# A change to a kernel

A Trainium2 kernel in Tile for eight cores. Each change is traced through the code before it is run; then its result is given, and at the end why.

## The inputs

From the reference program:

~~~python
D_MODEL = 2048
BATCH = 1
SEQ = 256
DEPTH = 1
DEC_BATCH = 1
DEC_SEQ = 256
PAST_LEN = 128
GRID_W = 64
NA_HEADS = 8
NA_HEAD_DIM = 128
NA_WIN_H = 8
NA_WIN_W = 16
MLA_HEADS = 8
Q_LORA = 512
KV_LORA = 512
NOPE_DIM = 128
ROPE_DIM = 64
V_DIM = 128
ROPE_BASE = 10000.0
Q_BLOCK = 128
N_EXPERTS = 16
EC_CAPACITY = 2
EXPERT_FF = 1024
EPS = 1e-6
NA_WIDTH = NA_HEADS * NA_HEAD_DIM
MLA_WIDTH = MLA_HEADS * V_DIM
MIX_WIDTH = NA_WIDTH + MLA_WIDTH
QK_DIM = NOPE_DIM + ROPE_DIM
P_TOTAL = 3 * NA_WIDTH + Q_LORA + KV_LORA + ROPE_DIM
SPLITS = (NA_WIDTH, 2 * NA_WIDTH, 3 * NA_WIDTH, 3 * NA_WIDTH + Q_LORA, 3 * NA_WIDTH + Q_LORA + KV_LORA)
kernel_name = 'hymba_na_mla_expert_choice_encoder'
_drawn_inputs = setup_float32
def setup_float32(seed: int = 0) -> dict:
    key = jax.random.key(0)
    ks = jax.random.split(key, 24)
    f32 = jnp.float32
    L = DEPTH
    def nrm(k, shape, fan_in):
        return jax.random.normal(k, shape, f32) * (fan_in ** -0.5)
    def gain(k, shape):
        return 1.0 + 0.05 * jax.random.normal(k, shape, f32)
    return {
        'x_prompt': jax.random.normal(ks[0], (BATCH, SEQ, D_MODEL), f32),
        'x_sample': jax.random.normal(ks[1], (DEC_BATCH, DEC_SEQ, D_MODEL), f32),
        'norm1_g': gain(ks[2], (L, D_MODEL)),
        'w_in': nrm(ks[3], (L, D_MODEL, P_TOTAL), D_MODEL),
        'na_q_norm': gain(ks[4], (L, NA_HEAD_DIM)),
        'na_k_norm': gain(ks[5], (L, NA_HEAD_DIM)),
        'na_rpb': 0.02 * jax.random.normal(ks[6], (L, NA_HEADS, 2 * NA_WIN_H - 1, 2 * NA_WIN_W - 1), f32),
        'q_a_norm': gain(ks[7], (L, Q_LORA)),
        'w_q_up': nrm(ks[8], (L, Q_LORA, MLA_HEADS * QK_DIM), Q_LORA),
        'kv_a_norm': gain(ks[9], (L, KV_LORA)),
        'w_kv_up': nrm(ks[10], (L, KV_LORA, MLA_HEADS * (NOPE_DIM + V_DIM)), KV_LORA),
        'mla_qn_norm': gain(ks[11], (L, NOPE_DIM)),
        'mla_qr_norm': gain(ks[12], (L, ROPE_DIM)),
        'mla_kn_norm': gain(ks[13], (L, NOPE_DIM)),
        'mla_kr_norm': gain(ks[14], (L, ROPE_DIM)),
        'na_out_norm': gain(ks[15], (L, NA_WIDTH)),
        'mla_out_norm': gain(ks[16], (L, MLA_WIDTH)),
        'w_out': nrm(ks[17], (L, MIX_WIDTH, D_MODEL), MIX_WIDTH),
        'norm2_g': gain(ks[18], (L, D_MODEL)),
        'w_router': nrm(ks[19], (L, D_MODEL, N_EXPERTS), D_MODEL),
        'w_gate': nrm(ks[20], (L, N_EXPERTS, D_MODEL, EXPERT_FF), D_MODEL),
        'w_up': nrm(ks[21], (L, N_EXPERTS, D_MODEL, EXPERT_FF), D_MODEL),
        'w_down': nrm(ks[22], (L, N_EXPERTS, EXPERT_FF, D_MODEL), EXPERT_FF),
    }
def setup_float32(seed=0):
    import zlib
    import numpy as np
    out = dict(_drawn_inputs(seed))
    spreads = {}
    factors = {'na_rpb': 3.702,
     'mla_qr_norm': 3.684,
     'mla_kr_norm': 3.103,
     'mla_qn_norm': 4.958,
     'mla_kn_norm': 4.629,
     'norm2_g': 2.785}
    for name, (base, spread) in spreads.items():
        noise = np.random.default_rng([zlib.crc32(name.encode()), seed]).standard_normal(out[name].shape)
        drawn = base * np.exp(spread * noise) if base else spread * noise
        out[name] = __import__('jax').numpy.asarray(drawn.astype(out[name].dtype))
    for name, factor in factors.items():
        out[name] = (out[name] * factor).astype(out[name].dtype)
    return out
def setup_inputs():
    return {k: jnp.asarray(v).astype(jnp.bfloat16) for k, v in setup_float32(0).items()}
~~~

## The kernel

This version passes the check below. Parts that the changes do not touch are left out, as marked.

~~~python
import numpy as np
from concourse import bass, mybir
CORES = ("core_a", "core_b", "hbm")
F32 = mybir.dt.float32
BF = mybir.dt.bfloat16
F16 = mybir.dt.float16
ACT = mybir.ActivationFunctionType
ALU = mybir.AluOpType
# ... lines 9 to 16 stand in the diff
        "q_a_norm": (None, ("core_b", "hbm")),
        "kv_a_norm": (None, ("core_b", "hbm")),
        "w_q_up": (None, None, CORES),
        "w_kv_up": (None, None, CORES),
        "na_out_norm": (None, CORES),
        "mla_out_norm": (None, CORES),
        "w_out": (None, None, CORES),
        "w_gate": (None, CORES, None, None),
        "w_up": (None, CORES, None, None),
        "w_down": (None, CORES, None, None),
    }
def _tables():
    i = np.arange(256)
    inv = (1.0 / (np.float32(10000.0) ** (np.arange(16, dtype=np.float32) / np.float32(16)))).astype(np.float32)
    ar = (i // 64).astype(np.float32)[:, None] * inv
    ac = (i % 64).astype(np.float32)[:, None] * inv
    tab = np.zeros((128, 256), np.float32)
    for d in range(64):
        a = ar if d < 32 else ac
        j = d % 16
        tab[d] = np.cos(a[:, j])
        tab[64 + d] = np.sin(a[:, j]) * (-1.0 if d % 32 < 16 else 1.0)
# ... lines 39 to 41 left out
    slot = (np.arange(128) % 32 + 1).astype(np.float32)[:, None]
# ... lines 43 to 50 left out
def kernel(tc, ins, outs):
    nc = tc.nc
    pid = nc.partition_id()
    tab, eye, dup, rsum, slot, erep = _tables()
    erep_t = erep
    iota = np.tile(np.arange(1, 33, dtype=np.float32)[None], (128, 1))
    half8 = np.zeros((128, 2), np.float32)
    half8[:4, 0] = 1 / 512.0
    half8[4:8, 1] = 1 / 512.0
    d_eye = nc.inline_tensor(eye, name="c_eye")
    cst = np.concatenate([tab, dup, rsum, slot, iota, half8], axis=1)
    d_cst = nc.inline_tensor(np.ascontiguousarray(cst), name="c_cst")
    d_erep = nc.inline_tensor(erep_t, name="c_erep")
    own = np.zeros((8, 128, 72), np.float32)
    for c in range(8):
        own[c, :, 0] = float(c >= 4)
        own[c, :, 1:65] = tab[:, (c % 4) * 64:(c % 4) * 64 + 64]
        for sx in range(2):
            for e in range(2):
                own[c, sx * 32 + 2 * c + e, 65 + sx * 2 + e] = 1.0
    d_own = nc.inline_tensor(own.reshape(8 * 128, 72), name="c_own")
# ... lines 72 to 86 stand in the diff
            S.activation(out=out, in_=in_, func=ACT.Ln, scale=scale, bias=bias)
# ... lines 88 to 97 stand in the diff
        S.dma_start(out=gr[0:16], in_=ins["norm1_g"][0].rearrange("(k p) -> k p", p=128))
        G.dma_start(out=eyef[:], in_=d_eye[:, :])
        nc.sync.dma_start(out=wl[:], in_=win[:, :, bass.ds(pid * 128 + 3072, 128)])
        for s, k in enumerate(("x_prompt", "x_sample")):
            xv = ins[k][0].rearrange("(t p) d -> p t d", p=128)
            for t in range(2):
                nc.sync.dma_start(out=x[:, 2 * s + t], in_=xv[:, t])
        eyeb = sb.tile([128, 128], BF, name="eyeb")
        V.tensor_copy(out=eyeb[:], in_=eyef[:])
        eyeh = sb.tile([128, 128], F16, name="eyeh")
        V.tensor_copy(out=eyeh[:], in_=eyef[:])
        S.dma_start(out=gr[40:41], in_=ins["q_a_norm"][0:1, :])
        S.dma_start(out=gr[41:42], in_=ins["kv_a_norm"][0:1, :])
        owt = sb.tile([128, 72], F32, name="owt")
        G.dma_start(out=owt[:], in_=d_own[bass.ds(pid * 128, 128), :])
        cstt = sb.tile([128, 435], F32, name="cstt")
        G.dma_start(out=cstt[:], in_=d_cst[:, :])
        flg, tabo = owt[:, 0:1], owt[:, 1:65]
        esel = owt[0:48, 65:69].rearrange("p (s e) -> p s e", s=2)
        tabt, dupt, rsumt = cstt[:, 0:256], cstt[:, 256:384], cstt[:, 384:400]
        slott, iotat, half8t = cstt[:, 400:401], cstt[:, 401:433], cstt[0:8, 433:435]
        nc.sync.dma_start(out=wpe[:], in_=win[:, :, 4096:4160])
        for i in range(3):
            nc.sync.dma_start(out=wqkv[:, i], in_=win[:, :, bass.ds(pid * 128 + 1024 * i, 128)])
        for r, n in ((32, "na_q_norm"), (33, "na_k_norm"), (34, "mla_qn_norm"), (35, "mla_kn_norm"),
                     (38, "na_out_norm"), (39, "mla_out_norm")):
            G.dma_start(out=gr[r:r + 1], in_=ins[n][0:1, :])
        for r, n in ((36, "mla_qr_norm"), (37, "mla_kr_norm")):
            G.dma_start(out=gr[r:r + 1, 0:64], in_=ins[n][0:1, :])
            src = ins[n][0:1, :].rearrange("o (a b c) -> o a b c", a=2, b=2)
            dst = gr[r:r + 1, 64:128].rearrange("o (a b c) -> o a b c", a=2, b=2)
# ... lines 129 to 139 stand in the diff
        V.memset(onesb[:], 1.0)
        onesf = sb.tile([128, 128], F32, name="onesf")
        V.memset(onesf[:], 1.0)
        chunks = []
        wge = [ins["w_gate"][0, e].rearrange("(k p) f -> p k f", p=128) for e in range(2)]
        wue = [ins["w_up"][0, e].rearrange("(k p) f -> p k f", p=128) for e in range(2)]
        wde = [ins["w_down"][0, e].rearrange("(k p) f -> p k f", p=128) for e in range(2)]
        order = [(src[e][:, kq * 2:kq * 2 + 2]) for kq in range(8) for src in (wge, wue) for e in range(2)]
# ... lines 148 to 162 stand in the diff
        T.transpose(p[:], gr[0:16], eyeb[:16, :16])
# ... lines 164 to 179 stand in the diff
                for kk in range(8):
                    T.transpose(p[:, kk], x[:, t, (k + kk) * 128:(k + kk + 1) * 128], eyeb[:])
                if k == 0 and t < 3:
                    S.copy(out=xT[:, k:k + 8, t * 128:(t + 1) * 128], in_=p[:])
                else:
# ... lines 185 to 191 stand in the diff
        for w in (lhi, llo):
            for k in range(16):
                mm(lat_ps[:], lhsT=w[:, k], rhs=xT[:, k], start=n == 0, stop=n == 31)
                n += 1
        p = ps((128, 48), BF)
        T.transpose(p[:], gr[:], eyeb[:48, :48])
        V.tensor_copy(out=gc[:], in_=p[:])
        gl = sb.tile([128, 1], F32, name="gl")
        V.tensor_tensor(out=gl[:], in0=gc[:, 41:42], in1=gc[:, 40:41], op=ALU.subtract)
        V.scalar_tensor_tensor(out=gl[:], in0=gl[:], scalar=flg, in1=gc[:, 40:41], op0=ALU.mult, op1=ALU.add)
        tq = sb.tile([128, 256], F32, name="tq")
        V.tensor_scalar(out=tq[:], in0=tabt, scalar1=gc[:, 36:37], scalar2=None, op0=ALU.mult)
# ... lines 204 to 214 stand in the diff
        for t in (phi, plo):
            tv = t[:].rearrange("p k (h a b c) -> p k h a b c", h=2, a=2, b=2)
            for b in range(2):
                for a in range(2):
                    G.tensor_copy(out=tv[:, :, 1, a, b], in_=tv[:, :, 0, a, 1 - b])
        gw = wqkv[:].bitcast(F16)
        for i in range(3):
            G.tensor_tensor(out=gw[:, i], in0=wqkv[:, i], in1=g1b, op=ALU.mult)
        ms1 = sb.tile([128, 4], F32, name="ms1")
        V.tensor_scalar(out=ms1[:], in0=ssq[:], scalar1=1.0 / 2048, scalar2=EPS, op0=ALU.mult, op1=ALU.add)
        r1 = sb.tile([128, 4], F32, name="r1")
        rsq(r1[:], ms1[:])
# ... lines 227 to 249 stand in the diff
        for w in (phi, plo):
            for k in range(16):
                mm(kp[:], lhsT=w[:, k], rhs=xTo[:, k], start=n == 0, stop=n == 31)
                n += 1
        kpt = wk.tile([128, 64], F32, name="kpt", tag="s1")
        V.tensor_tensor(out=kpt[:], in0=kp[:], in1=tk[:], op=ALU.mult)
        kps = wk.tile([64, 64], F32, name="kps", tag="s2")
        S.activation(out=kps[:], in_=kp[0:64], func=ACT.Square, scale=0.125)
        kd = ps((128, 64))
        mm(kd[:], lhsT=dupt, rhs=kpt[:], start=True, stop=True)
        km = ps((128, 64))
        mm(km[:], lhsT=onesf[0:64, :], rhs=kps[:], start=True, stop=False)
        mm(km[:], lhsT=onesb[0:1, :], rhs=eps1o[:], start=False, stop=True)
# ... lines 263 to 302 stand in the diff
            return rr
        qk = []
        for i in range(2):
# ... lines 306 to 315 stand in the diff
                mm(pv[:, t], lhsT=xT[:, k, t * 128:(t + 1) * 128], rhs=gw[:, 2, k], start=k == 0, stop=k == 15)
        for t in range(4):
            S.activation(out=vna[:, t], in_=pv[:, t], func=ACT.Copy, scale=r1[:, t:t + 1])
# ... lines 319 to 333 stand in the diff
                        S.activation(out=e[:], in_=sc[:], func=ACT.Exp, bias=nm[:], accum_out=sm[:])
                    else:
                        V.tensor_reduce(out=nm[:], in_=sp[:], axis=AX.X, op=ALU.max, negate=True)
                        V.tensor_scalar(out=nm[:], in0=nm[:], scalar1=scale, scalar2=None, op0=ALU.mult)
                        S.activation(out=e[:], in_=sp[:], func=ACT.Exp, bias=nm[:], scale=scale, accum_out=sm[:])
                    V.reciprocal(out=sm[:], in_=sm[:])
                    V.tensor_scalar(out=e[:], in0=e[:], scalar1=sm[:], scalar2=None, op0=ALU.mult)
                    tp = ps((128, 2, 128), F16)
                    for kt in range(2):
                        T.transpose(tp[:, kt], e[:, kt * 128:(kt + 1) * 128], eyeh[:])
                    V.tensor_copy(out=pT[:, :, q], in_=tp[:])
# ... lines 345 to 375 stand in the diff
        mm(Dk[:], lhsT=onesb[0:1, 0:1], rhs=eps1[:], start=False, stop=True)
        epsk = sb.tile([1, 512], BF, name="epsk")
        V.tensor_scalar(out=epsk[:], in0=Dk[:], scalar1=EPS, scalar2=None, op0=ALU.mult)
        Dv = ps((128, 4))
        for t in range(4):
            mm(Dv[:, t:t + 1], lhsT=lss[:, t * 128:(t + 1) * 128], rhs=half8t[:, 1:2], start=True, stop=True)
# ... lines 382 to 388 stand in the diff
            for a in range(2):
                G.tensor_copy(out=wv[:, :, 1, a, b], in_=wv[:, :, 0, a, 1 - b])
        def up(out, wts, base):
            n = 0
            for k in range(4):
                for h in range(2):
                    mm(out, lhsT=wts(k), rhs=lall[:, base + k, h * 512:(h + 1) * 512], start=n == 0, stop=n == 7)
# ... lines 396 to 402 stand in the diff
        up(kn[:], lambda k: wkv[:, k, 0:128], 4)
        normed(kn, gc[:, 35:36], knT, F32, onesf, 128 ** -0.5, epsk)
# ... lines 405 to 418 stand in the diff
            for k in range(4):
                for h in range(2):
                    mm(pv[:, t], lhsT=lall[:, 4 + k, h * 512 + t * 128:h * 512 + (t + 1) * 128], rhs=wkv[:, k, 128:256],
                       start=n == 0, stop=n == 7)
                    n += 1
        for t in range(4):
            S.activation(out=vm[:, t], in_=pv[:, t], func=ACT.Copy, scale=rkv[:, t:t + 1])
        def score_mla(sp, s, q):
            t = 2 * s + q
            mm(sp[:], lhsT=qnT[:, t * 128:(t + 1) * 128], rhs=knT[:, s * 256:(s + 1) * 256], start=True, stop=False)
            mm(sp[:], lhsT=qpT[:, t * 128:(t + 1) * 128], rhs=kpT[:, s * 256:(s + 1) * 256], start=False, stop=True)
        attention(score_mla, vm, False, 192 ** -0.5, gc[:, 39:40], omla[:], oss[:, 1])
        with tc.collective(replica_groups=GROUPS, shared_outs=[oall[0], oall[1], ossall[:]], sems=3) as cc:
            i0 = cc.remote_dma_broadcast_einops(oall[0], ona[:], remote_sem=cc.sems[0], repeat="R p f -> S p R f")
            i1 = cc.remote_dma_broadcast_einops(ossall[:].rearrange("p a f -> p (a f)"), oss[:].rearrange("p a f -> p (a f)"),
                                                remote_sem=cc.sems[1], repeat="R p f -> S (R p) f")
            i2 = cc.remote_dma_broadcast_einops(oall[1], omla[:], remote_sem=cc.sems[2], repeat="R p f -> S p R f")
# ... lines 436 to 451 stand in the diff
            r = rnt[:, i]
# ... lines 453 to 460 stand in the diff
                a = ps()
# ... lines 462 to 471 stand in the diff
        lp = ps((16, 512))
# ... lines 473 to 494 stand in the diff
            i2 = cc.remote_dma_broadcast_einops(hall[:], hown[:].rearrange("p a f -> p (a f)"), remote_sem=cc.sems[2], repeat="R p f -> S p R f")
# ... lines 496 to 501 stand in the diff
            mm(lg_ps[:, t, 0:16], lhsT=lpall[:, sl], rhs=rsumt, start=True, stop=True)
            mm(lg_ps[:, t, 16:17], lhsT=hsall[:, sl], rhs=onesf[0:8, 0:1], start=True, stop=True)
        r2 = sb.tile([128, 4], F32, name="r2")
        V.tensor_scalar(out=r2[:], in0=lg_ps[:, :, 16], scalar1=1.0 / 2048, scalar2=EPS, op0=ALU.mult, op1=ALU.add)
        rsq(r2[:], r2[:])
        aff = sb.tile([128, 4, 16], F32, name="aff")
        V.tensor_tensor(out=aff[:], in0=lg_ps[:, :, 0:16], in1=r2[:].unsqueeze(2).to_broadcast([128, 4, 16]), op=ALU.mult)
# ... lines 509 to 516 stand in the diff
        at_ps = ps((48, 256))
# ... lines 518 to 537 stand in the diff
        V.tensor_copy(out=posb[:], in_=posf[:])
        ow_ps = ps((128, 4, 4))
        for t in range(4):
            s, q = t // 2, t % 2
            sl = slice(q * 128, (q + 1) * 128)
            mm(ow_ps[:, t, 0:2], lhsT=posf[:, sl], rhs=esel[:, s], start=True, stop=True)
# ... lines 544 to 555 stand in the diff
        V.tensor_copy(out=rg[:, :, 1:3], in_=ow[:, :, 2:4])
        sl_ps = ps((128, 3))
        for t in range(4):
            mm(sl_ps[:], lhsT=sf[:, t].rearrange("p e s j -> p (e s j)"), rhs=rg[:, t], start=t == 0, stop=t == 3)
        slv = sb.tile([128, 2], F32, name="slv")
# ... lines 561 to 567 stand in the diff
                k = k4 * 4 + kk
                for s in range(2):
                    for q in range(2):
                        t = 2 * s + q
                        o = t * 256 + (k % 2) * 128
                        mm(p[:, kk].rearrange("p (e s j) -> p e s j", e=2, s=2)[:, :, s], lhsT=hall[:, k // 2, o:o + 128], rhs=sbf[:, t, :, s],
                           start=q == 0, stop=q == 1)
# ... lines 575 to 582 stand in the diff
                    k = kq * 2 + kk
                    for nh in range(2):
# ... lines 585 to 597 stand in the diff
                T.transpose(p[:, kk], hid[:, (k4 * 4 + kk) * 128:(k4 * 4 + kk + 1) * 128], eyeb[:])
            V.tensor_copy(out=hidT[:, k4 * 4:k4 * 4 + 4], in_=p[:])
        dn = [ps() for _ in range(4)]
        for k in range(8):
            ch = stream[32 + k * 2:34 + k * 2]
            for n4 in range(4):
# ... lines 604 to 629 stand in the diff
        ov = oall2[:].rearrange("p r (t f) -> p t r f", t=4)
        for t in range(4):
            dst = outs[t // 2][0, (t % 2) * 128:(t % 2) * 128 + 128, :].rearrange("p (r f) -> p r f", r=8)
            (nc.sync if t % 2 else nc.scalar).dma_start(out=dst, in_=ov[:, t])
~~~

## The check

Each version is built for the chip and then run in the instruction-level simulator with its race detector on. The run must end, and the outputs must be finite and agree with the reference within bounds. A version can fail by a data race, a semaphore race, a deadlock, NaN or inf, wrong values, a read of memory that it has not written, or a refusal by the build. The simulator fills memory that was never written with NaN and refuses most reads of bytes that still belong to an earlier tile. Tile gives a tile its slot at its first write; tiles of one tag take their slots in the order in which the code first writes them, while other ready work may be reordered; a deadlock over slots is found when the kernel is built.

## Change 1, to the kernel above

~~~diff
--- before.py
+++ after.py
@@ -9,8 +9,9 @@
 AX = mybir.AxisListType
 EPS = 1e-6
 GROUPS = [list(range(8))]
-NA_BUFS = 15
-NB_BUFS = 6
+KB = 1024
+N_C = 16
+CHUNK_AT = [130 + 4 * i for i in range(N_C)] + [54 + 4 * i for i in range(7)] + [82 + 4 * i for i in range(8)]
 def input_shard_spec():
     return {
         "na_rpb": (None, CORES, None, None),
@@ -72,15 +73,14 @@
     from contextlib import ExitStack
     with ExitStack() as ctx:
         sb = ctx.enter_context(tc.tile_pool(name="sb", bufs=1))
-        ex = ctx.enter_context(tc.tile_pool(name="ex", bufs=1))
-        wk = ctx.enter_context(tc.tile_pool(name="wk", bufs=2))
-        wp = ctx.enter_context(tc.tile_pool(name="wp", bufs=NA_BUFS))
+        ar = ctx.enter_context(tc.tile_pool(name="ar", bufs=1))
+        wk = ctx.enter_context(tc.tile_pool(name="wk", bufs=3))
+        def at(off, shape, dt, name, bufs=1):
+            return ar.tile(shape, dt, name=name, tag=name, offset=int(off * KB), bufs=bufs)
         psp = ctx.enter_context(tc.tile_pool(name="ps", bufs=8, space=bass.MemoryType.PSUM))
         dr = ctx.enter_context(tc.tile_pool(name="dr", bufs=1, space=bass.MemoryType.DRAM))
         def ps(shape=(128, 512), dt=F32, name="ps"):
             return psp.tile(list(shape), dt, name=name, tag="ps")
-        early_stack = ExitStack()
-        er = early_stack.enter_context(tc.tile_pool(name="er", bufs=1))
         V, S, G, T = nc.vector, nc.scalar, nc.gpsimd, nc.tensor
         mm = T.matmul
         def rsq(out, in_, scale=1.0, bias=0.0):
@@ -88,10 +88,10 @@
             S.activation(out=out, in_=out, func=ACT.Exp, scale=-0.5)
         S.preload_act_table_set("natural_log_exp_and_others")
         win = ins["w_in"][0].rearrange("(k p) n -> p k n", p=128)
-        wl = er.tile([128, 16, 128], BF, name="wl", tag="wa")
-        wpe = er.tile([128, 16, 64], BF, name="wpe")
-        wqkv = er.tile([128, 3, 16, 128], BF, name="wqkv")
-        x = er.tile([128, 4, 2048], BF, name="x", tag="xl")
+        wl = at(54, [128, 16, 128], BF, "wl")
+        wpe = at(74, [128, 16, 64], BF, "wpe")
+        wqkv = at(34, [128, 3, 16, 128], BF, "wqkv")
+        x = at(16, [128, 4, 2048], BF, "x")
         eyef = sb.tile([128, 128], F32, name="eyef")
         gr = sb.tile([48, 128], BF, name="gr")
         V.memset(gr[:], 0.0)
@@ -129,11 +129,11 @@
             for b in range(2):
                 G.dma_start(out=dst[:, :, b], in_=src[:, :, 1 - b])
         G.dma_start(out=gr[16:32], in_=ins["norm2_g"][0].rearrange("(k p) -> k p", p=128))
-        wq = er.tile([128, 4, 192], BF, name="wq")
+        wq = at(82, [128, 4, 192], BF, "wq")
         nc.sync.dma_start(out=wq[:], in_=ins["w_q_up"][0].rearrange("(k p) n -> p k n", p=128))
-        wkv = er.tile([128, 4, 256], BF, name="wkv")
+        wkv = at(83.5, [128, 4, 256], BF, "wkv")
         nc.sync.dma_start(out=wkv[:], in_=ins["w_kv_up"][0].rearrange("(k p) n -> p k n", p=128))
-        wo = sb.tile([128, 16, 256], BF, name="wo")
+        wo = at(46, [128, 16, 256], BF, "wo")
         wr = sb.tile([128, 2, 16], BF, name="wr")
         g2o = sb.tile([128, 2], BF, name="g2o")
         onesb = sb.tile([128, 128], BF, name="onesb")
@@ -148,15 +148,17 @@
         order += [wde[e][:, kq:kq + 1] for kq in range(8) for e in range(2)]
         stream = []
         prev = []
-        def push(pool, n):
-            for _ in range(n):
+        def push(count):
+            for _ in range(count):
                 src = order[len(stream)]
-                t = pool.tile([128, 2048], BF, name="wch", tag="wch")
+                n = len(stream)
+                t = ar.tile([128, 2048], BF, name="wch", tag="wch%d" % n, offset=CHUNK_AT[n % len(CHUNK_AT)] * KB)
                 i = nc.sync.dma_start(out=t[:].rearrange("p (k f) -> p k f", f=src.shape[2]), in_=src)
-                if len(prev) >= 3:
-                    tc.add_manual_dep(i.ins, prev[-3].ins.name, mybir.DependencyInfo(mybir.DependencyClass.Sync, mybir.DependencyReason.DATA), reason="pace")
+                if len(prev) >= 2:
+                    tc.add_manual_dep(i.ins, prev[-2].ins.name, mybir.DependencyInfo(mybir.DependencyClass.Sync, mybir.DependencyReason.DATA), reason="pace")
                 prev.append(i)
                 stream.append(t)
+        push(N_C)
         gc = sb.tile([128, 48], F32, name="gc")
         g1c = sb.tile([128, 16], F32, name="g1c")
         p = ps((128, 16), BF)
@@ -164,16 +166,16 @@
         V.tensor_copy(out=g1c[:], in_=p[:])
         g1b = g1c[:].unsqueeze(2).to_broadcast([128, 16, 128])
         lhi = wl
-        llo = er.tile([128, 16, 128], BF, name="llo", tag="wb")
+        llo = at(58, [128, 16, 128], BF, "llo")
         for k in range(0, 16, 4):
             ks = slice(k, k + 4)
-            lf = wk.tile([128, 4, 128], F32, name="lf", tag="f5")
+            lf = at(114, [128, 4, 128], F32, "f5", 2)
             V.tensor_tensor(out=lf[:], in0=wl[:, ks], in1=g1b[:, ks], op=ALU.mult)
             S.copy(out=lhi[:, ks], in_=lf[:])
             V.tensor_tensor(out=llo[:, ks], in0=lf[:], in1=lhi[:, ks], op=ALU.subtract)
         ssq = sb.tile([128, 4], F32, name="ssq")
-        junk = er.tile([128, 2048], BF, name="junk", tag="junk")
-        xT = ex.tile([128, 16, 512], BF, name="xT", tag="big")
+        junk = at(70, [128, 2048], BF, "junk")
+        xT = at(0, [128, 16, 512], BF, "xT")
         for t in range(4):
             for k in range(0, 16, 8):
                 p = ps((128, 8, 128), BF)
@@ -185,7 +187,25 @@
                     V.tensor_copy(out=xT[:, k:k + 8, t * 128:(t + 1) * 128], in_=p[:])
         for t in range(4):
             S.activation(out=junk[:], in_=x[:, t], func=ACT.Square, accum_out=ssq[:, t:t + 1])
-        payf = er.tile([128, 576], F32, name="payf")
+        rp = at(70, [64, 15, 128], BF, "rp")
+        V.memset(rp[:], 0.0)
+        rpbb = at(91.5, [64, 15, 31], BF, "rpbb")
+        G.dma_start(out=rpbb[:], in_=ins["na_rpb"][0].rearrange("o a b -> o (a b)").to_broadcast([64, 465]).rearrange("o (a b) -> o a b", b=31))
+        V.tensor_copy(out=rp[:, :, 48:79], in_=rpbb[:])
+        dscr = dr.tile([64 * 1920], BF, name="dscr")
+        G.dma_start(out=dscr[:].rearrange("(a b) -> a b", a=64), in_=rp[:].rearrange("p a b -> p (a b)"))
+        bias = at(90.5, [128, 2, 4, 64], BF, "bias")
+        for rq in range(4):
+            base = (7 - rq) * 128 + 63
+            src = bass.AP(tensor=dscr[:].tensor, offset=dscr[:].offset + base, ap=[[1919, 64], [128, 4], [1, 64]])
+            G.dma_start(out=bias[(rq % 2) * 64:(rq % 2) * 64 + 64, rq // 2], in_=src)
+        for h in range(2):
+            b = bias[h * 64:h * 64 + 64].rearrange("p q r c -> p (q r) c")
+            G.affine_select(out=b[:, :, 0:48], in_=b[:, :, 0:48], pattern=[[0, 8], [1, 48]], compare_op=ALU.is_ge,
+                            fill=-1e30, base=8, channel_multiplier=-1)
+            G.affine_select(out=b[:, :, 16:64], in_=b[:, :, 16:64], pattern=[[0, 8], [-1, 48]], compare_op=ALU.is_ge,
+                            fill=-1e30, base=7 - 16, channel_multiplier=1)
+        payf = at(78, [128, 576], F32, "payf")
         pay = payf[:, 0:512].bitcast(BF)
         lat_ps = ps()
         n = 0
@@ -204,11 +224,11 @@
         tk = sb.tile([128, 64], F32, name="tk")
         V.tensor_scalar(out=tk[:], in0=tabo, scalar1=gc[:, 37:38], scalar2=None, op0=ALU.mult)
         g1b6 = g1c[:].unsqueeze(2).to_broadcast([128, 16, 64])
-        phi = er.tile([128, 16, 128], BF, name="phi")
-        plo = er.tile([128, 16, 128], BF, name="plo")
+        phi = at(62, [128, 16, 128], BF, "phi")
+        plo = at(66, [128, 16, 128], BF, "plo")
         for k in range(0, 16, 8):
             ks = slice(k, k + 8)
-            pf = wk.tile([128, 8, 64], F32, name="pf", tag="f5")
+            pf = at(114, [128, 8, 64], F32, "f5", 2)
             V.tensor_tensor(out=pf[:], in0=wpe[:, ks], in1=g1b6[:, ks], op=ALU.mult)
             S.copy(out=phi[:, ks, 0:64], in_=pf[:])
             V.tensor_tensor(out=plo[:, ks, 0:64], in0=pf[:], in1=phi[:, ks, 0:64], op=ALU.subtract)
@@ -227,23 +247,23 @@
         p = ps((1, 512))
         for t in range(4):
             mm(p[:, t * 128:(t + 1) * 128], lhsT=ms1[:, t:t + 1], rhs=eyef[:], start=True, stop=True)
-        eps1 = sb.tile([1, 512], BF, name="eps1")
+        eps1 = at(111.5, [1, 512], BF, "eps1")
         V.tensor_scalar(out=eps1[:], in0=p[:], scalar1=EPS, scalar2=None, op0=ALU.mult)
         xres = sb.tile([128, 2, 512], BF, name="xres")
         V.tensor_copy(out=xres[:], in_=xT[:, bass.ds(pid * 2, 2), :])
-        xTo = er.tile([128, 16, 64], BF, name="xTo")
+        xTo = at(76, [128, 16, 64], BF, "xTo")
         V.tensor_copy(out=xTo[:], in_=xT[:, :, bass.ds(pid * 64, 64)])
         eps1o = sb.tile([1, 64], BF, name="eps1o")
         V.tensor_copy(out=eps1o[:], in_=eps1[:, bass.ds(pid * 64, 64)])
-        lg = wk.tile([128, 512], F32, name="lg", tag="f5")
+        lg = at(114, [128, 512], F32, "f5", 2)
         V.tensor_scalar(out=lg[:], in0=lat_ps[:], scalar1=gl[:], scalar2=None, op0=ALU.mult)
-        lsq = wk.tile([128, 512], BF, name="lsq", tag="b5")
+        lsq = at(118, [128, 512], BF, "b5", 2)
         S.activation(out=lsq[:], in_=lat_ps[:], func=ACT.Square)
         V.tensor_copy(out=pay[:, 0:512], in_=lg[:])
         V.tensor_tensor(out=pay[:, 512:1024], in0=lg[:], in1=pay[:, 0:512], op=ALU.subtract)
         p = ps((1, 512))
         mm(p[:], lhsT=onesb[:, 0:1], rhs=lsq[:], start=True, stop=True)
-        pay2 = ex.tile([1, 512], F32, name="pay2")
+        pay2 = at(109.5, [1, 512], F32, "pay2")
         V.tensor_copy(out=pay2[:], in_=p[:])
         kp = ps((128, 64))
         n = 0
@@ -263,40 +283,22 @@
         kr = wk.tile([128, 64], F32, name="kr", tag="s3")
         rsq(kr[:], km[:])
         V.tensor_tensor(out=payf[:, 512:576], in0=kd[:], in1=kr[:], op=ALU.mult)
-        lallf = er.tile([128, 8, 576], F32, name="lall", tag="xl")
+        lallf = at(16, [128, 8, 576], F32, "lall")
         lall = lallf[:, :, 0:512].bitcast(BF)
-        lss = ex.tile([8, 512], F32, name="lss")
+        lss = at(107.5, [8, 512], F32, "lss")
         with tc.collective(replica_groups=GROUPS, shared_outs=[lallf[:], lss[:]], sems=2) as cc:
             i1 = cc.remote_dma_broadcast_einops(lss[:], pay2[:], remote_sem=cc.sems[0], repeat="R p f -> S (R p) f")
             i2 = cc.remote_dma_broadcast_einops(lallf[:], payf[:], remote_sem=cc.sems[1], repeat="R p f -> S p R f")
             cc.wait_inc(cc.sems[0], i1, acquire=[lss[:]])
             cc.wait_inc(cc.sems[1], i2, acquire=[lallf[:]])
-        push(wp, NA_BUFS)
-        rp = er.tile([64, 15, 128], BF, name="rp", tag="junk")
-        V.memset(rp[:], 0.0)
-        rpbb = er.tile([64, 15, 31], BF, name="rpbb")
-        nc.scalar.dma_start(out=rpbb[:], in_=ins["na_rpb"][0].rearrange("o a b -> o (a b)").to_broadcast([64, 465]).rearrange("o (a b) -> o a b", b=31))
-        V.tensor_copy(out=rp[:, :, 48:79], in_=rpbb[:])
-        dscr = dr.tile([64 * 1920], BF, name="dscr")
-        nc.scalar.dma_start(out=dscr[:].rearrange("(a b) -> a b", a=64), in_=rp[:].rearrange("p a b -> p (a b)"))
-        bias = er.tile([128, 2, 4, 64], BF, name="bias")
-        for rq in range(4):
-            base = (7 - rq) * 128 + 63
-            src = bass.AP(tensor=dscr[:].tensor, offset=dscr[:].offset + base, ap=[[1919, 64], [128, 4], [1, 64]])
-            nc.scalar.dma_start(out=bias[(rq % 2) * 64:(rq % 2) * 64 + 64, rq // 2], in_=src)
-        for h in range(2):
-            b = bias[h * 64:h * 64 + 64].rearrange("p q r c -> p (q r) c")
-            G.affine_select(out=b[:, :, 0:48], in_=b[:, :, 0:48], pattern=[[0, 8], [1, 48]], compare_op=ALU.is_ge,
-                            fill=-1e30, base=8, channel_multiplier=-1)
-            G.affine_select(out=b[:, :, 16:64], in_=b[:, :, 16:64], pattern=[[0, 8], [-1, 48]], compare_op=ALU.is_ge,
-                            fill=-1e30, base=7 - 16, channel_multiplier=1)
+        push(7)
         def normed(raw, gain, out, sqdt, ones, scale, epsrow, K=128, M=128):
-            sq = wk.tile([K, 512], sqdt, name="sq", tag="sq" + str(sqdt))
+            sq = at(92.5 if sqdt == BF else 94.5, [K, 512], sqdt, "sqb" if sqdt == BF else "sqf", 2)
             S.activation(out=sq[:], in_=raw[0:K], func=ACT.Square, scale=scale)
             m = ps((M, 512))
             mm(m[:], lhsT=ones[0:K, 0:M], rhs=sq[:], start=True, stop=False)
             mm(m[:], lhsT=onesb[0:1, 0:M], rhs=epsrow[:], start=False, stop=True)
-            rr = wk.tile([M, 512], F32, name="rr", tag="rr")
+            rr = at(98.5, [M, 512], F32, "rr", 2)
             rsq(rr[:], m[:])
             if gain is not None:
                 V.scalar_tensor_tensor(out=out, in0=raw[:], scalar=gain, in1=rr[:], op0=ALU.mult, op1=ALU.mult)
@@ -306,10 +308,10 @@
             raw = ps()
             for k in range(16):
                 mm(raw[:], lhsT=gw[:, i, k], rhs=xT[:, k], start=k == 0, stop=k == 15)
-            o = er.tile([128, 512], F16, name="qkna%d" % i)
+            o = at(87.5 + i, [128, 512], F16, "qkna%d" % i)
             normed(raw, gc[:, 32 + i:33 + i], o[:], BF, onesb, 128 ** -0.5, eps1)
             qk.append(o)
-        vna = er.tile([128, 4, 128], F16, name="vna")
+        vna = at(89.5, [128, 4, 128], F16, "vna")
         pv = ps((128, 4, 128))
         for t in range(4):
             for k in range(16):
@@ -319,15 +321,15 @@
         def attention(score, vt, biased, scale, gcol, o_sb, ssrow):
             op = ps()
             for s in range(2):
-                pT = wk.tile([128, 2, 2, 128], F16, name="pT", tag="pT")
+                pT = at(104.5, [128, 2, 2, 128], F16, "pT", 2)
                 for q in range(2):
                     sp = ps((128, 256))
                     score(sp, s, q)
                     nm = wk.tile([128, 1], F32, name="nm", tag="nm")
-                    e = wk.tile([128, 256], F16, name="e", tag="e")
+                    e = at(106.5, [128, 256], F16, "e", 2)
                     sm = wk.tile([128, 1], F32, name="sm", tag="sm")
                     if biased:
-                        sc = wk.tile([128, 256], F32, name="sc", tag="sc")
+                        sc = at(102.5, [128, 256], F32, "sc", 2)
                         V.scalar_tensor_tensor(out=sc[:], in0=sp[:], scalar=scale, in1=bias[:, q].rearrange("p r c -> p (r c)"),
                                                op0=ALU.mult, op1=ALU.add)
                         V.tensor_reduce(out=nm[:], in_=sc[:], axis=AX.X, op=ALU.max, negate=True)
@@ -345,31 +347,31 @@
                 for kt in range(2):
                     mm(op[:, s * 256:(s + 1) * 256], lhsT=vt[:, 2 * s + kt], rhs=pT[:, kt].rearrange("p a b -> p (a b)"),
                        start=kt == 0, stop=kt == 1)
-            sq = wk.tile([128, 512], BF, name="osq", tag="b5")
+            sq = at(118, [128, 512], BF, "b5", 2)
             S.activation(out=sq[:], in_=op[:], func=ACT.Square)
             V.tensor_scalar(out=o_sb, in0=op[:], scalar1=gcol, scalar2=None, op0=ALU.mult)
             p = ps((1, 512))
             mm(p[:], lhsT=onesb[:, 0:1], rhs=sq[:], start=True, stop=True)
             V.tensor_copy(out=ssrow, in_=p[:])
-        ona = ex.tile([128, 512], F16, name="ona")
-        omla = ex.tile([128, 512], F16, name="omla")
-        oss = ex.tile([1, 2, 512], F32, name="oss")
+        ona = at(120, [128, 512], F16, "ona")
+        omla = at(121, [128, 512], F16, "omla")
+        oss = at(122, [1, 2, 512], F32, "oss")
         def score_na(sp, s, q):
             t = 2 * s + q
             mm(sp[:], lhsT=qk[0][:, t * 128:(t + 1) * 128], rhs=qk[1][:, s * 256:(s + 1) * 256], start=True, stop=True)
         attention(score_na, vna, True, 128 ** -0.5, gc[:, 38:39], ona[:], oss[:, 0])
-        oallt = ex.tile([128, 2, 8, 512], F16, name="oallt", tag="big")
+        oallt = at(0, [128, 2, 8, 512], F16, "oallt")
         oall = [oallt[:, 0], oallt[:, 1]]
-        ossall = ex.tile([8, 2, 512], F32, name="ossall")
+        ossall = at(126, [8, 2, 512], F32, "ossall")
         nc.sync.dma_start(out=wo[:], in_=ins["w_out"][0].rearrange("(k p) n -> p k n", p=128))
         G.dma_start(out=wr[:], in_=ins["w_router"][0, bass.ds(pid * 256, 256), :].rearrange("(h p) e -> p h e", p=128))
         G.dma_start(out=g2o[:], in_=ins["norm2_g"][0, bass.ds(pid * 256, 256)].rearrange("(h p) -> p h", p=128))
         wr2 = sb.tile([128, 2, 16], F32, name="wr2")
-        V.tensor_tensor(out=wr2[:], in0=wr[:], in1=g2o[:].unsqueeze(2).to_broadcast([128, 2, 16]), op=ALU.mult)
+        G.tensor_tensor(out=wr2[:], in0=wr[:], in1=g2o[:].unsqueeze(2).to_broadcast([128, 2, 16]), op=ALU.mult)
         Dq = ps((1, 512))
         mm(Dq[:], lhsT=half8t[:, 0:1], rhs=lss[:], start=True, stop=False)
         mm(Dq[:], lhsT=onesb[0:1, 0:1], rhs=eps1[:], start=False, stop=True)
-        epsq = sb.tile([1, 512], BF, name="epsq")
+        epsq = at(112.5, [1, 512], BF, "epsq")
         V.tensor_scalar(out=epsq[:], in0=Dq[:], scalar1=EPS, scalar2=None, op0=ALU.mult)
         Dk = ps((1, 512))
         mm(Dk[:], lhsT=half8t[:, 1:2], rhs=lss[:], start=True, stop=False)
@@ -382,7 +384,7 @@
         rkv = sb.tile([128, 4], F32, name="rkv")
         V.scalar_tensor_tensor(out=rkv[:], in0=ms1[:], scalar=EPS, in1=Dv[:], op0=ALU.mult, op1=ALU.add)
         rsq(rkv[:], rkv[:])
-        wqp = er.tile([128, 4, 128], BF, name="wqp")
+        wqp = at(85.5, [128, 4, 128], BF, "wqp")
         G.tensor_copy(out=wqp[:, :, 0:64], in_=wq[:, :, 128:192])
         wv = wqp[:].rearrange("p k (h a b c) -> p k h a b c", h=2, a=2, b=2)
         for b in range(2):
@@ -396,7 +398,7 @@
                     n += 1
         qn = ps()
         up(qn[:], lambda k: wq[:, k, 0:128], 0)
-        qkT = er.tile([128, 2, 512], F32, name="qkT", tag="wa")
+        qkT = at(34, [128, 2, 512], F32, "qkT")
         qnT, knT = qkT[:, 0], qkT[:, 1]
         normed(qn, gc[:, 34:35], qnT, F32, onesf, 128 ** -0.5, epsq)
         kn = ps()
@@ -405,14 +407,14 @@
         qp = ps()
         up(qp[:], lambda k: wqp[:, k], 0)
         qpr = normed(qp, None, None, F32, onesf, 0.125, epsq, K=64)
-        qpt = wk.tile([128, 512], F32, name="qpt", tag="f5")
+        qpt = at(114, [128, 512], F32, "f5", 2)
         V.tensor_tensor(out=qpt[:].rearrange("p (s i) -> p s i", s=2), in0=qp[:].rearrange("p (s i) -> p s i", s=2),
                         in1=tq[:].unsqueeze(1).to_broadcast([128, 2, 256]), op=ALU.mult)
-        qkP = er.tile([128, 2, 512], F32, name="qkP", tag="wb")
+        qkP = at(38, [128, 2, 512], F32, "qkP")
         qpT, kpT = qkP[:, 0], qkP[:, 1]
         V.tensor_tensor(out=qpT, in0=qpt[:], in1=qpr[:], op=ALU.mult)
         V.tensor_copy(out=kpT.rearrange("p (r i) -> p r i", r=8), in_=lallf[:, :, 512:576])
-        vm = er.tile([128, 4, 128], F16, name="vm")
+        vm = at(86.5, [128, 4, 128], F16, "vm")
         pv = ps((128, 4, 128))
         for t in range(4):
             n = 0
@@ -436,16 +438,11 @@
             cc.wait_inc(cc.sems[0], i0, acquire=[oall[0]])
             cc.wait_inc(cc.sems[1], i1, acquire=[ossall[:]])
             cc.wait_inc(cc.sems[2], i2, acquire=[oall[1]])
-        early_stack.close()
-        late = ctx.enter_context(tc.tile_pool(name="late", bufs=1, reuse_waits="tile"))
-        wpb = ctx.enter_context(tc.tile_pool(name="wpb", bufs=NB_BUFS, reuse_waits="tile"))
-        push(wpb, NB_BUFS)
-        erept = late.tile([48, 2048], BF, name="erept")
-        G.dma_start(out=erept[:], in_=d_erep[0:48, :])
+        push(8)
         c8 = sb.tile([8, 128], F32, name="c8")
         V.memset(c8[:], 1.0 / 1024)
         rn = []
-        rnt = late.tile([128, 2, 512], F32, name="rnt", tag="l4b")
+        rnt = at(16, [128, 2, 512], F32, "rnt")
         for i in range(2):
             m = ps()
             mm(m[:], lhsT=c8[:], rhs=ossall[:, i], start=True, stop=True)
@@ -453,8 +450,8 @@
             V.tensor_scalar(out=r, in0=m[:], scalar1=EPS, scalar2=None, op0=ALU.add)
             rsq(r, r)
             rn.append(r)
-        hT = late.tile([128, 2, 512], F32, name="hT", tag="l4a")
-        hTb = late.tile([128, 2, 512], BF, name="hTb", tag="l2a")
+        hT = at(20, [128, 2, 512], F32, "hT")
+        hTb = at(24, [128, 2, 512], BF, "hTb")
         for h in range(2):
             ab = []
             for i in range(2):
@@ -462,10 +459,10 @@
                 for k in range(8):
                     mm(a[:], lhsT=wo[:, i * 8 + k, h * 128:(h + 1) * 128], rhs=oall[i][:, k], start=k == 0, stop=k == 7)
                 ab.append(a)
-            t1 = wk.tile([128, 512], F32, name="t1", tag="f5")
+            t1 = at(114, [128, 512], F32, "f5", 2)
             V.tensor_tensor(out=t1[:], in0=ab[0][:], in1=rn[0], op=ALU.mult)
             V.tensor_tensor(out=t1[:], in0=t1[:], in1=xres[:, h], op=ALU.add)
-            t2 = wk.tile([128, 512], F32, name="t2", tag="f5")
+            t2 = at(114, [128, 512], F32, "f5", 2)
             V.tensor_tensor(out=t2[:], in0=ab[1][:], in1=rn[1], op=ALU.mult)
             V.tensor_tensor(out=hT[:, h], in0=t1[:], in1=t2[:], op=ALU.add)
             S.copy(out=hTb[:, h], in_=hT[:, h])
@@ -473,22 +470,22 @@
         hs = ps((1, 512))
         for h in range(2):
             mm(lp[:], lhsT=wr2[:, h], rhs=hT[:, h], start=h == 0, stop=h == 1)
-            hsq = wk.tile([128, 512], BF, name="hsq", tag="b5")
+            hsq = at(118, [128, 512], BF, "b5", 2)
             S.activation(out=hsq[:], in_=hT[:, h], func=ACT.Square)
             mm(hs[:], lhsT=onesb[:, 0:1], rhs=hsq[:], start=h == 0, stop=h == 1)
-        lpay = late.tile([16, 512], F32, name="lpay")
+        lpay = at(28, [16, 512], F32, "lpay")
         V.tensor_copy(out=lpay[:], in_=lp[:])
-        hpay = late.tile([1, 512], F32, name="hpay")
+        hpay = at(30, [1, 512], F32, "hpay")
         V.tensor_copy(out=hpay[:], in_=hs[:])
-        hown = late.tile([128, 4, 256], BF, name="hown")
+        hown = at(26, [128, 4, 256], BF, "hown")
         hp = ps((128, 4, 256), BF)
         for t in range(4):
             for h in range(2):
                 T.transpose(hp[:, t, h * 128:(h + 1) * 128], hTb[:, h, t * 128:(t + 1) * 128], eyeb[:])
         S.copy(out=hown[:], in_=hp[:])
-        lpall = late.tile([128, 512], F32, name="lpall")
-        hsall = late.tile([8, 512], F32, name="hsall")
-        hall = ex.tile([128, 8, 1024], BF, name="hall", tag="big")
+        lpall = at(32, [128, 512], F32, "lpall")
+        hsall = at(42, [8, 512], F32, "hsall")
+        hall = at(0, [128, 8, 1024], BF, "hall")
         with tc.collective(replica_groups=GROUPS, shared_outs=[lpall[:], hsall[:], hall[:]], sems=3) as cc:
             i0 = cc.remote_dma_broadcast_einops(lpall[:], lpay[:], remote_sem=cc.sems[0], repeat="R p f -> S (R p) f")
             i1 = cc.remote_dma_broadcast_einops(hsall[:], hpay[:], remote_sem=cc.sems[1], repeat="R p f -> S (R p) f")
@@ -496,6 +493,8 @@
             cc.wait_inc(cc.sems[0], i0, acquire=[lpall[:]])
             cc.wait_inc(cc.sems[1], i1, acquire=[hsall[:]])
             cc.wait_inc(cc.sems[2], i2, acquire=[hall[:]])
+        erept = at(50, [48, 2048], BF, "erept")
+        G.dma_start(out=erept[:], in_=d_erep[0:48, :])
         lg_ps = ps((128, 4, 17))
         for t in range(4):
             sl = slice(t * 128, (t + 1) * 128)
@@ -509,8 +508,9 @@
         mx = sb.tile([128, 4], F32, name="mx")
         V.tensor_reduce(out=mx[:], in_=aff[:], axis=AX.X, op=ALU.max)
         V.tensor_tensor(out=aff[:], in0=aff[:], in1=mx[:].unsqueeze(2).to_broadcast([128, 4, 16]), op=ALU.subtract)
-        S.activation(out=aff[:], in_=aff[:], func=ACT.Exp)
-        S.preload_act_table_set("silu_and_others")
+        last_exp = S.activation(out=aff[:], in_=aff[:], func=ACT.Exp)
+        pre = S.preload_act_table_set("silu_and_others")
+        tc.add_manual_dep(pre.ins, last_exp.ins.name, mybir.DependencyInfo(mybir.DependencyClass.NoSync, mybir.DependencyReason.DATA), reason="order")
         V.tensor_reduce(out=mx[:], in_=aff[:], axis=AX.X, op=ALU.add)
         V.reciprocal(out=mx[:], in_=mx[:])
         V.tensor_tensor(out=aff[:], in0=aff[:], in1=mx[:].unsqueeze(2).to_broadcast([128, 4, 16]), op=ALU.mult)
@@ -518,20 +518,20 @@
         for t in range(4):
             s, q = t // 2, t % 2
             mm(at_ps[s * 32:s * 32 + 16, q * 128:(q + 1) * 128], lhsT=aff[:, t], rhs=eyef[:], start=True, stop=True)
-        affT = sb.tile([48, 256], F32, name="affT")
+        affT = at(34, [48, 256], F32, "affT")
         V.memset(affT[:], 0.0)
         for s in range(2):
             V.tensor_copy(out=affT[s * 32:s * 32 + 16], in_=at_ps[s * 32:s * 32 + 16])
-        work = sb.tile([48, 256], F32, name="work")
+        work = at(35, [48, 256], F32, "work")
         cur = affT
         m8 = sb.tile([48, 8], F32, name="m8")
         for it in range(4):
             V.max(out=m8[:], in_=cur[:])
             V.match_replace(out=work[:], in_to_replace=m8[:], in_values=cur[:], imm_value=-1.0)
             cur = work
-        mask = sb.tile([48, 256], F32, name="mask")
+        mask = at(36, [48, 256], F32, "mask")
         V.tensor_scalar(out=mask[:], in0=work[:], scalar1=-1.0, scalar2=None, op0=ALU.is_equal)
-        posf = sb.tile([48, 256], F32, name="posf")
+        posf = at(37, [48, 256], F32, "posf")
         V.tensor_tensor_scan(out=posf[:], data0=mask[:], data1=mask[:], initial=0.0, op0=ALU.add, op1=ALU.bypass)
         V.tensor_tensor(out=posf[:], in0=posf[:], in1=mask[:], op=ALU.mult)
         posb = sb.tile([48, 256], BF, name="posb")
@@ -544,12 +544,12 @@
             mm(ow_ps[:, t, 2:4], lhsT=affT[:, sl], rhs=esel[:, s], start=True, stop=True)
         ow = sb.tile([128, 4, 4], F32, name="ow")
         V.tensor_copy(out=ow[:], in_=ow_ps[:])
-        sf = late.tile([128, 4, 2, 2, 32], F32, name="sf")
+        sf = at(28, [128, 4, 2, 2, 32], F32, "sf")
         V.memset(sf[:], 0.0)
         for t in range(4):
             for el in range(2):
                 V.tensor_scalar(out=sf[:, t, el, t // 2], in0=iotat, scalar1=ow[:, t, el:el + 1], scalar2=None, op0=ALU.is_equal)
-        sbf = late.tile([128, 4, 2, 2, 32], BF, name="sbf")
+        sbf = at(30, [128, 4, 2, 2, 32], BF, "sbf")
         V.tensor_copy(out=sbf[:], in_=sf[:])
         rg = sb.tile([128, 4, 3], F32, name="rg")
         V.tensor_copy(out=rg[:, :, 0], in_=r2[:])
@@ -561,7 +561,7 @@
         V.tensor_copy(out=slv[:, 0:1], in_=sl_ps[:, 0:1])
         V.tensor_copy(out=slv[0:64, 1:2], in_=sl_ps[0:64, 1:2])
         V.tensor_copy(out=slv[64:128, 1:2], in_=sl_ps[64:128, 2:3])
-        xeT = late.tile([128, 16, 128], BF, name="xeT")
+        xeT = at(46, [128, 16, 128], BF, "xeT")
         for k4 in range(4):
             p = ps((128, 4, 128))
             for kk in range(4):
@@ -575,8 +575,9 @@
             V.tensor_tensor(out=xeT[:, k4 * 4:k4 * 4 + 4], in0=p[:],
                             in1=gc[:, 16 + k4 * 4:20 + k4 * 4].unsqueeze(2).to_broadcast([128, 4, 128]), op=ALU.mult)
         gu = [[ps() for _ in range(2)] for _ in range(2)]
-        push(wp, len(order) - len(stream))
         for kq in range(8):
+            if kq >= 1:
+                push(min(4, len(order) - len(stream)))
             for m in range(2):
                 ch = stream[kq * 4 + m * 2:kq * 4 + m * 2 + 2]
                 for kk in range(2):
@@ -585,13 +586,13 @@
                         for e in range(2):
                             mm(gu[m][nh][e * 64:(e + 1) * 64], lhsT=xeT[:, k, e * 64:(e + 1) * 64],
                                rhs=ch[e][:, kk * 1024 + nh * 512:kk * 1024 + (nh + 1) * 512], start=k == 0, stop=k == 15)
-        hid = late.tile([128, 1024], BF, name="hid", tag="l2a")
+        hid = at(24, [128, 1024], BF, "hid")
         for nh in range(2):
-            sg = wk.tile([128, 512], F32, name="sg", tag="f5")
+            sg = at(114, [128, 512], F32, "f5", 2)
             S.activation(out=sg[:], in_=gu[0][nh][:], func=ACT.Silu, scale=slv[:, 0:1])
             V.scalar_tensor_tensor(out=hid[:, nh * 512:(nh + 1) * 512], in0=gu[1][nh][:], scalar=slv[:, 0:1], in1=sg[:],
                                    op0=ALU.mult, op1=ALU.mult)
-        hidT = late.tile([128, 8, 128], BF, name="hidT")
+        hidT = at(42, [128, 8, 128], BF, "hidT")
         for k4 in range(2):
             p = ps((128, 4, 128), BF)
             for kk in range(4):
@@ -604,26 +605,26 @@
                 for e in range(2):
                     mm(dn[n4][e * 64:(e + 1) * 64], lhsT=hidT[:, k, e * 64:(e + 1) * 64],
                        rhs=ch[e][:, n4 * 512:(n4 + 1) * 512], start=k == 0, stop=k == 7)
-        ye = late.tile([128, 8, 256], BF, name="ye", tag="l4a")
+        ye = at(20, [128, 8, 256], BF, "ye")
         for n4 in range(4):
             V.tensor_scalar(out=ye[:, n4 * 2:n4 * 2 + 2].rearrange("p a b -> p (a b)"), in0=dn[n4][:], scalar1=slv[:, 1:2], scalar2=None, op0=ALU.mult)
-        yall = late.tile([128, 8, 256], BF, name="yall", tag="l4b")
+        yall = at(16, [128, 8, 256], BF, "yall")
         with tc.collective(replica_groups=GROUPS, shared_outs=[yall[:]], sems=1) as cc:
             i0 = cc.remote_dma_broadcast_einops(yall[:], ye[:], remote_sem=cc.sems[0], rearrange="R p S f -> S p R f")
             cc.wait_inc(cc.sems[0], i0, acquire=[yall[:]])
-        P = late.tile([128, 8, 2, 256], BF, name="P")
+        P = at(34, [128, 8, 2, 256], BF, "P")
         for R in range(8):
             p = ps((128, 2, 256))
             for s in range(2):
                 mm(p[:, s], lhsT=erept[:, R * 256 + s * 128:R * 256 + (s + 1) * 128], rhs=posb[:], start=True, stop=True)
             V.tensor_scalar(out=P[:, R], in0=p[:], scalar1=slott, scalar2=None, op0=ALU.is_equal)
-        oown = late.tile([128, 4, 256], BF, name="oown")
+        oown = at(44, [128, 4, 256], BF, "oown")
         for t in range(4):
             p = ps((128, 256))
             for R in range(8):
                 mm(p[:], lhsT=P[:, R, t // 2, (t % 2) * 128:(t % 2) * 128 + 128], rhs=yall[:, R], start=R == 0, stop=R == 7)
             V.tensor_tensor(out=oown[:, t], in0=p[:], in1=hown[:, t], op=ALU.add)
-        oall2 = ex.tile([128, 8, 1024], BF, name="oall2", tag="big")
+        oall2 = at(0, [128, 8, 1024], BF, "oall2")
         with tc.collective(replica_groups=GROUPS, shared_outs=[oall2[:]], sems=1) as cc:
             i0 = cc.remote_dma_broadcast_einops(oall2[:], oown[:].rearrange("p a f -> p (a f)"), remote_sem=cc.sems[0], repeat="R p f -> S p R f")
             cc.wait_inc(cc.sems[0], i0, acquire=[oall2[:]])
~~~

### Trace

1. Hunks in order.
- Header: `NA_BUFS`/`NB_BUFS` go; `CHUNK_AT` holds 16+7+8 = 31 offsets.
- Pools: `ex`, `er`, `late`, `wp`, `wpb` go; `ar` with explicit KiB offsets arrives; `wk` gets 3 buffers.
- Early tiles move to `at(...)`.
- `push` loses its pool argument, paces on `prev[-2]`, and runs as 16, 7, 8, then up to 4 per `kq`.
- The `rp`/`dscr`/`bias` block moves before `payf`, onto the GpSimd queue.
- The attention, collective and late tiles get offsets; `wr2` goes to GpSimd; `erept` loads later; a manual order edge goes before the silu preload.

2. Leftover names. Does a remaining line use a removed pool? The unchanged lines printed allocate only from `sb`, `wk`, `dr`, `ps` and, in the diff, `at`. No printed line names `er`, `ex`, `late`, `wp` or `early_stack`.

3. Space, since the arena ends at 130+16·4 = 194 KiB = 198656 B. `sb`, rounded up to 32 B:
- `eyef` 512, `gr` 256, `eyeb` 256, `eyeh` 256, `owt` 288, `cstt` 1760, `wr` 64, `g2o` 32, `onesb` 256, `onesf` 512: 4192.
- `gc` 192, `g1c` 64, `ssq` 32, `gl` 32, `tq` 1024, `tk` 256, `ms1` 32, `r1` 32, `xres` 2048, `eps1o` 128: 3840.
- `wr2` 128, `epsk` 1024, `rkv` 32, `c8` 512, `r2` 32, `aff` 256, `mx` 32, `m8` 32, `posb` 512, `ow` 64, `rg` 64, `slv` 32: 2720.

That makes 10752. `wk` has s1, s2, s3 at 256 and nm, sm at 32, times 3 = 2496. The total is 211904. The Trainium skill gives about 208 KiB usable, about 212,800 B. It fits with about 900 B left, tight enough that an unseen constant or coarser padding would matter.

4. Static overlaps among early tiles, in KiB: `xT` 0–16, `x` 16–32, `wqkv` 34–46, `wo` 46–54, `wl` 54–58, `llo` –62, `phi` –66, `plo` –70, `junk` –74, `wpe` –76, `xTo` –78, `payf` 78–80.25, `wq` 82–83.5, `wkv` –85.5, `wqp` –86.5, `vm` –87.5, `qkna` –89.5, `vna` –90.5, `bias` –91.5, `rpbb` 91.5 plus 930 B, so below 92.5. Then `sqb` 92.5–94.5, `sqf` –98.5, `rr` –102.5, `sc` –104.5, `pT` –106.5, `e` –107.5, `lss` –109.5, `pay2` –111.5, `eps1` –112.5, `epsq` –113.5, `f5` 114–118, `b5` –120, `ona`, `omla` –122, `oss` –126, `ossall` –130. No two tiles needed together share bytes.

5. Reuse over time, low area. `lall` is 8·576·4 = 18 KiB, 16–34, over `x`, whose last reads are the transposes and `S.activation(out=junk[:], in_=x[:, t]...)`, earlier in the code. `qkT` 34–38 and `qkP` 38–42 lie over `wqkv`, last read through `gw` for `vna`. Over `lall`, dead after `vm` and `kpT`, come `rnt` 16–20, `hT` –24, `hTb` –26, `hown` –28, `lpay` –30, `hpay` –32, `lpall` –34. `hsall` 42–44 sits where only `wqkv` was. All follow the last reads.

6. Later tiles. `sf` 28–30 covers `lpay`, a broadcast source. Could the memset pass the outgoing send? Tile records the remote DMA as a reader of `lpay`, and a new holder of the bytes has to wait for its accessors; the passing code likewise put late pools over `payf`'s bytes. How the send's completion is counted is not printed. `sbf` covers 1 KiB of `hpay` in the same way. `affT`, `work`, `mask`, `posf` take 34–38 after `qkT`. `P` 34–42 comes after `ow_ps` read `posf` and `affT`; its operand `posb` lives in `sb`. `hid` covers `hTb`, already transposed. `ye` covers `hT` after `hsq` and `lp`; `yall` covers `rnt`. `hidT` 42–44 comes after `hsall` was read; `oown` 44–46 is free. `xeT` 46–50 and `erept` 50–54 follow the last `wo` matmul. `hown` 26–28 stays whole to the final add.

7. Chunks. `push(7)` writes 54–82 after the first collective: wl/llo/phi/plo, `rp`, `wpe`/`xTo`, `payf`; the `kp` loop and `payf` send precede it. `push(8)` writes 82–114 after the second; the last readers of `eps1` (`Dk`), `epsq` (the `qp` norm) and `lss` (`Dv`) precede it. That makes 31 chunks. `order` has 32+16 = 48.

First trip, kq=0: chunks 0–3, no push. kq=1: n=31..34 take offsets 130..142, over chunks 0–3, whose matmuls are already written. kq=4: n=43..46 cover chunks 12–15, read at kq=3. kq=5: n=47 goes to 54, over chunk 16, read at kq=4; later pushes are `min(4, 0)`. kq=7 reads 28–31, and 31 came at kq=1. The down loop reads 32–47, all pushed. No chunk is overwritten before its reader is recorded.

8. Can the sync queue block itself? `push(7)` waits for the `payf` send, and the `wo` load stands behind it; that send needs neither. `push(8)` waits on attention and the second collective, neither of which needs a later sync load. Chunk 31 waits for kq=0's matmuls, which need chunks 0–3, loaded at the start. The pacing edge points backward only. No cycle appears.

9. Independent first writes: could `V.memset(affT[:], 0.0)` at 34, or the `sf` memset, run before `qkT` or `lall` take the bytes? Neither has a data input, so the scheduler might find them ready. If overlapping offsets were claimed out of code order, `qkT` would wait on `affT`, which in turn waits on data from `qkT`. The printed lines do not show how the pool orders overlapping tags; nothing in them establishes such an inversion. This remains a residual risk, not a finding.

10. The `bias` block. `rp` at 70 follows `junk`'s last write. `rpbb` DMA, `V.tensor_copy`, `dscr` DMA, `bias` loads and `affine_select` are chained through tracked tiles; the Trainium skill says two DMAs on one queue are unordered, so the `dscr` read needs the semaphore that Tile derives from the DRAM tile. GpSimd waits there on Vector, which waits on ScalarE's squares of `x`; neither waits on later GpSimd work. The loads do not transpose, so they are legal on GpSimd.

11. Small operands. `G.tensor_tensor` for `wr2` reads and writes SBUF only, with a broadcast form already used for `gw`. The new NoSync edge pins the silu preload behind the last Exp; later ScalarE work is Silu and copies. That `preload_act_table_set` returns an object with `.ins` is not shown. `f5` is 2048 B at every use and `b5` is 1024 B, so two slots match the offsets. PSUM allocation order does not change.

12. Weighing. No certain fault was met. The riskiest new access is the write of chunk 31 at 130 KiB; it waits for chunk 0's matmuls, and those do not need it. What remains is the margin of about 900 B and the unseen ordering of overlapping offsets. The forecast is that the version passes; if not, a build refusal or a deadlock over claimed bytes would be met first.

Verdict before the run: it passes the check (chance of passing: 77 in 100).

### Result

The version passed the check.

## Why change 1 passed

A near version deadlocked:

~~~text
concourse.bass_interp.DeadlockException: Deadlock detected!
Tile erept_921 (needed by I-922, InstDMACopy from kernel.py::443) is waiting for a slot of tag 'erept' (without tag= or offset=, a tile's tag is its name) of pool 'ar' (bufs=1); live tiles on the bytes of that tag's free slots: wo_161.
Tile rp_471 (needed by I-472, InstMemset from kernel.py::278) is waiting for a slot of tag 'rp' (without tag= or offset=, a tile's tag is its name) of pool 'ar' (bufs=1); live tiles on the bytes of that tag's free slots: wch_465.
[cut]
~~~

From that version to this one (the hunks that bear on the fault; one other is left out):

~~~diff
--- before.py
+++ after.py
@@ -188,4 +188,22 @@
         for t in range(4):
             S.activation(out=junk[:], in_=x[:, t], func=ACT.Square, accum_out=ssq[:, t:t + 1])
+        rp = at(70, [64, 15, 128], BF, "rp")
+        V.memset(rp[:], 0.0)
+        rpbb = at(91.5, [64, 15, 31], BF, "rpbb")
+        G.dma_start(out=rpbb[:], in_=ins["na_rpb"][0].rearrange("o a b -> o (a b)").to_broadcast([64, 465]).rearrange("o (a b) -> o a b", b=31))
+        V.tensor_copy(out=rp[:, :, 48:79], in_=rpbb[:])
+        dscr = dr.tile([64 * 1920], BF, name="dscr")
+        G.dma_start(out=dscr[:].rearrange("(a b) -> a b", a=64), in_=rp[:].rearrange("p a b -> p (a b)"))
+        bias = at(90.5, [128, 2, 4, 64], BF, "bias")
+        for rq in range(4):
+            base = (7 - rq) * 128 + 63
+            src = bass.AP(tensor=dscr[:].tensor, offset=dscr[:].offset + base, ap=[[1919, 64], [128, 4], [1, 64]])
+            G.dma_start(out=bias[(rq % 2) * 64:(rq % 2) * 64 + 64, rq // 2], in_=src)
+        for h in range(2):
+            b = bias[h * 64:h * 64 + 64].rearrange("p q r c -> p (q r) c")
+            G.affine_select(out=b[:, :, 0:48], in_=b[:, :, 0:48], pattern=[[0, 8], [1, 48]], compare_op=ALU.is_ge,
+                            fill=-1e30, base=8, channel_multiplier=-1)
+            G.affine_select(out=b[:, :, 16:64], in_=b[:, :, 16:64], pattern=[[0, 8], [-1, 48]], compare_op=ALU.is_ge,
+                            fill=-1e30, base=7 - 16, channel_multiplier=1)
         payf = at(78, [128, 576], F32, "payf")
         pay = payf[:, 0:512].bitcast(BF)
@@ -275,22 +293,4 @@
             cc.wait_inc(cc.sems[1], i2, acquire=[lallf[:]])
         push(7)
-        rp = at(70, [64, 15, 128], BF, "rp")
-        V.memset(rp[:], 0.0)
-        rpbb = at(91.5, [64, 15, 31], BF, "rpbb")
-        nc.scalar.dma_start(out=rpbb[:], in_=ins["na_rpb"][0].rearrange("o a b -> o (a b)").to_broadcast([64, 465]).rearrange("o (a b) -> o a b", b=31))
-        V.tensor_copy(out=rp[:, :, 48:79], in_=rpbb[:])
-        dscr = dr.tile([64 * 1920], BF, name="dscr")
-        nc.scalar.dma_start(out=dscr[:].rearrange("(a b) -> a b", a=64), in_=rp[:].rearrange("p a b -> p (a b)"))
-        bias = at(90.5, [128, 2, 4, 64], BF, "bias")
-        for rq in range(4):
-            base = (7 - rq) * 128 + 63
-            src = bass.AP(tensor=dscr[:].tensor, offset=dscr[:].offset + base, ap=[[1919, 64], [128, 4], [1, 64]])
-            nc.scalar.dma_start(out=bias[(rq % 2) * 64:(rq % 2) * 64 + 64, rq // 2], in_=src)
-        for h in range(2):
-            b = bias[h * 64:h * 64 + 64].rearrange("p q r c -> p (q r) c")
-            G.affine_select(out=b[:, :, 0:48], in_=b[:, :, 0:48], pattern=[[0, 8], [1, 48]], compare_op=ALU.is_ge,
-                            fill=-1e30, base=8, channel_multiplier=-1)
-            G.affine_select(out=b[:, :, 16:64], in_=b[:, :, 16:64], pattern=[[0, 8], [-1, 48]], compare_op=ALU.is_ge,
-                            fill=-1e30, base=7 - 16, channel_multiplier=1)
         def normed(raw, gain, out, sqdt, ones, scale, epsrow, K=128, M=128):
             sq = at(92.5 if sqdt == BF else 94.5, [K, 512], sqdt, "sqb" if sqdt == BF else "sqf", 2)
@@ -440,6 +440,4 @@
             cc.wait_inc(cc.sems[2], i2, acquire=[oall[1]])
         push(8)
-        erept = at(50, [48, 2048], BF, "erept")
-        G.dma_start(out=erept[:], in_=d_erep[0:48, :])
         c8 = sb.tile([8, 128], F32, name="c8")
         V.memset(c8[:], 1.0 / 1024)
@@ -496,4 +494,6 @@
             cc.wait_inc(cc.sems[1], i1, acquire=[hsall[:]])
             cc.wait_inc(cc.sems[2], i2, acquire=[hall[:]])
+        erept = at(50, [48, 2048], BF, "erept")
+        G.dma_start(out=erept[:], in_=d_erep[0:48, :])
         lg_ps = ps((128, 4, 17))
         for t in range(4):
~~~

The easiest place to break is the 70 KiB offset. `rp = at(70, [64, 15, 128], BF, "rp")` covers 3840 B there, and `push(7)` puts chunk 20 at 54 + 4·4 = 70.

In this version the whole `rp`, `dscr`, `bias` block stands before `payf`, hence before `push(7)`. `rp` therefore follows only `junk`, and chunk 20 waits for the copy of `rp` into `dscr`, which needs no chunk.

The near version wrote that block after `push(7)`. Its message names the pair: `rp_471` waits on live `wch_465`. The rest is read from the code, since the message is cut. Chunk 20 is freed by matmuls at kq=5, which need `xeT`, then the collectives, attention, `bias` and `rp` itself. That is a cycle found at the build, so no program existed.

The message also has `erept_921` waiting on `wo_161`: `erept` covers 50–54 and `wo` 46–54. The near version loaded `erept` before the `wo` matmuls; here it follows them. That wait was likely held up by the first, because those matmuls need `oall`, hence attention; whether it would block alone is not run.

The deciding rule comes from the message and the stated slot rule: a tile gets its bytes at its first write, and only when overlapping live tiles are released.

On a chip. No chip run of this version is shown, and a pass in the simulator leaves that open.

The trace in hindsight. Step 10 decided it with "`rp` at 70 follows `junk`'s last write", together with step 7, which lists `rp` under `push(7)`, and step 6, which puts `erept` after the last `wo` matmul. None says that the opposite order would close a cycle through chunk 20.

Step 11 is false in "later ScalarE work is Silu and copies": after the preload the printed ScalarE work is two Silu activations and the output DMAs, with no copy. Step 8 is false in "`push(8)` waits on attention and the second collective": its chunks lie at 82–114 KiB, while that collective's sources and destinations lie at 0–16 and 120–130. A `cc.wait_inc` by default executes nothing and holds no engine; later accesses to the acquired buffers wait for its count, and `push(8)` touches none of those, so `push(8)` waits on attention, not on that collective. The step's conclusion, no cycle, stands. The totals of steps 3 and 7 recount correctly.

The pass settles, for this build, that the tiles of step 3 fit (not the exact margin), that the claim order left open in step 9 closed no cycle, and that the preload of step 11 returns an object with `.ins`. Step 6 left the send's completion count open; the simulator reported no race there.

To carry over. When tiles are given fixed offsets and prefetched chunks share those bytes, check that each short-lived tile on them is first written before the prefetch whose release depends, through later work, on that tile.
